# A change to a kernel

A Trainium2 kernel in Tile. Each change is traced through the code before it is run; then its result is given, and at the end why.

## The inputs

From the reference program:

~~~python
D_MODEL = 2048
BATCH = 1
SEQ = 512
DEPTH = 2
EXPAND = 2
D_INNER = EXPAND * D_MODEL
CONV_K = 4
EPS = 1e-6
LRU_WIDTH = D_INNER // 2
LRU_BLOCKS = 16
LRU_BLOCK = LRU_WIDTH // LRU_BLOCKS
LRU_C = 8.0
MLSTM_WIDTH = D_INNER - LRU_WIDTH
MLSTM_HEADS = 4
MLSTM_DV = MLSTM_WIDTH // MLSTM_HEADS
MLSTM_DQK = MLSTM_DV // 2
MLSTM_CHUNK = 64
MLSTM_GATE_IN = MLSTM_HEADS * (2 * MLSTM_DQK + MLSTM_DV)
EVEN_IN = LRU_WIDTH + MLSTM_WIDTH + D_INNER
SSD_HEADDIM = 64
SSD_HEADS = D_INNER // SSD_HEADDIM
SSD_GROUPS = 8
SSD_HPG = SSD_HEADS // SSD_GROUPS
SSD_STATE = 128
SSD_CHUNK = 128
SSD_CONV_DIM = D_INNER + 2 * SSD_GROUPS * SSD_STATE
SSD_IN = D_INNER + SSD_CONV_DIM + SSD_HEADS
N_EVEN = (DEPTH + 1) // 2
N_ODD = DEPTH // 2
kernel_name = "hybrid_rglru_mlstm_ssd_trunk"
~~~

The reference program's inputs, by name, type and shape:

~~~text
x: float32 [1, 512, 2048]
e_norm: float32 [1, 2048]
e_w_in: float32 [1, 2048, 8192]
e_conv_l_w: float32 [1, 4, 2048]
e_conv_l_b: float32 [1, 2048]
e_lru_wa: float32 [1, 16, 128, 128]
e_lru_ba: float32 [1, 2048]
e_lru_wx: float32 [1, 16, 128, 128]
e_lru_bx: float32 [1, 2048]
e_lru_lam: float32 [1, 2048]
e_conv_m_w: float32 [1, 4, 2048]
e_conv_m_b: float32 [1, 2048]
e_w_q: float32 [1, 4, 512, 256]
e_w_k: float32 [1, 4, 512, 256]
e_w_v: float32 [1, 4, 512, 512]
e_w_o: float32 [1, 4, 512, 512]
e_w_if: float32 [1, 4096, 8]
e_b_if: float32 [1, 8]
e_m_norm: float32 [1, 4, 512]
e_w_out: float32 [1, 4096, 2048]
o_norm: float32 [1, 2048]
o_w_in: float32 [1, 2048, 10304]
o_conv_w: float32 [1, 4, 6144]
o_conv_b: float32 [1, 6144]
o_dt_bias: float32 [1, 64]
o_a_log: float32 [1, 64]
o_d_skip: float32 [1, 64]
o_gnorm: float32 [1, 4096]
o_w_out: float32 [1, 4096, 2048]
final_norm: float32 [2048]
~~~

## The kernel

This version passes the check below.

~~~python
from contextlib import ExitStack
import numpy as np
import concourse.bass as bass
import concourse.tile as tile
from concourse import mybir
from concourse._compat import with_exitstack
F32 = mybir.dt.float32
F32R = mybir.dt.float32r
AF = mybir.ActivationFunctionType
ALU = mybir.AluOpType
PSUM = bass.MemoryType.PSUM
DRAM = bass.MemoryType.DRAM
P = 128
S = 512
D = 2048
KD = D // P
EPS = 1e-6
NH = 4
NG = 8
_W = [
    ("e_norm", 16),
    ("ident", 128), ("mask", 128), ("ones", 128), ("gsel", 36), ("o_norm", 16), ("f_norm", 16),
    ("cl_w", 64), ("cl_b", 16), ("ba", 16), ("bx", 16), ("lam", 16),
    ("cm_w", 64), ("cm_b", 16), ("m_norm", 16), ("b_i", 1), ("b_f", 1),
    ("oc_w", 192), ("oc_b", 48), ("dskip", 32), ("gnorm", 32),
    ("dt_b", 1), ("a_log", 1),
]
OFF = {}
_o = 0
for _n, _c in _W:
    OFF[_n] = (_o, _c)
    _o += _c
NPAR = _o
@with_exitstack
def trunk(ctx, tc, x_t, par, w_in0, w_qkvo, w_lru, w_if, w_out0, w_in1, w_out1, out):
    nc = tc.nc
    v, sc, gp, pe = nc.vector, nc.scalar, nc.gpsimd, nc.tensor
    MUL, ADD, SUB, MAX, MIN = ALU.mult, ALU.add, ALU.subtract, ALU.max, ALU.min
    cst = ctx.enter_context(tc.tile_pool(name="cst", bufs=1))
    wp = ctx.enter_context(tc.tile_pool(name="wp", bufs=3))
    pmm = ctx.enter_context(tc.tile_pool(name="pmm", bufs=3, space=PSUM))
    pax = ctx.enter_context(tc.tile_pool(name="pax", bufs=4, space=PSUM))
    pon = ctx.enter_context(tc.tile_pool(name="pon", bufs=1, space=PSUM))
    dr = ctx.enter_context(tc.tile_pool(name="dr", bufs=1, space=DRAM))
    def dma(o, i):
        return nc.sync.dma_start(o, i)
    prm = cst.tile([P, NPAR], F32, name="prm")
    def pc(name, j=0, n=1):
        o = OFF[name][0] + j
        return prm[:, o:o + n]
    ident = pc("ident", 0, 128)
    mask = pc("mask", 0, 128)
    ones = pc("ones", 0, 128)
    eps = cst.tile([P, 1], F32, name="eps")
    v.memset(eps, EPS)
    r_bc = cst.tile([P, S], F32, name="r_bc")
    acc_t = cst.tile([P, KD, S], F32, name="acc")
    acc = [acc_t[:, k] for k in range(KD)]
    xh = [cst.tile([P, S], F32R, name=f"xh{k}") for k in range(KD)]
    xl = [cst.tile([P, S], F32R, name=f"xl{k}") for k in range(KD)]
    xpairs = list(zip(xh, xl))
    raws = [cst.tile([P, S + 3], F32, name=f"raw{i}") for i in range(2)]
    for t in raws:
        v.memset(t[:, 0:3], 0.0)
    raw_i = [0]
    def next_raw():
        raw_i[0] += 1
        return raws[raw_i[0] % len(raws)]
    gens = []
    def spawn(g):
        gens.append([0, g])
        step(gens[-1])
    def step(e):
        try:
            e[0] = next(e[1])
        except StopIteration:
            gens.remove(e)
    def tick():
        for e in list(gens):
            e[0] -= 1
            if e[0] <= 0:
                step(e)
    def drain():
        while gens:
            tick()
    def load_w(src, n=512, dst=None):
        with tc.high_priority(offset=3000):
            raw = wp.tile([P, 512], F32, tag="wraw", name="wraw")
            if dst is None:
                hi = wp.tile([P, 512], F32R, tag="whi", name="whi", bufs=4)
                lo = wp.tile([P, 512], F32R, tag="wlo", name="wlo", bufs=4)
            else:
                hi, lo = dst
            nc.sync.dma_start(raw[:, :n], src)
            sc.copy(hi[:, :n], raw[:, :n])
            v.tensor_tensor(lo[:, :n], raw[:, :n], hi[:, :n].bitcast(F32), op=SUB)
        return hi, lo
    def mm3(ps, w, mov, first, last):
        (wh, wl), (mh, ml) = w, mov
        pe.matmul(ps, wh, mh, start=first, stop=False)
        pe.matmul(ps, wh, ml, start=False, stop=False)
        pe.matmul(ps, wl, mh, start=False, stop=last)
    def proj(ps, chunks, mov):
        n = len(mov)
        i = 0
        for c, src in enumerate(chunks):
            hi, lo = load_w(src)
            for kk in range(4):
                ks = slice(kk * P, (kk + 1) * P)
                mm3(ps, (hi[:, ks], lo[:, ks]), mov[i], i == 0, i == n - 1)
                i += 1
            if c < len(chunks) - 1:
                tick()
    def split(hi, lo, src):
        sc.copy(hi, src)
        v.tensor_tensor(lo, src, hi.bitcast(F32), op=SUB)
    def mmt(name="mm"):
        return pmm.tile([P, S], F32, tag="mm", name=name)
    def axt(name="ax"):
        return pax.tile([P, S], F32, tag="ax", name=name)
    def recip(dst, src, w=S):
        for o in range(0, w, P):
            v.reciprocal(dst[:, o:o + P], src[:, o:o + P])
    def rstd(dst, ssqs, n, tmp, w=S):
        ps = axt("rs")
        for i, q in enumerate(ssqs):
            pe.matmul(ps[:, :w], ones, q, start=(i == 0), stop=(i == len(ssqs) - 1))
        sc.activation(tmp, ps[:, :w], AF.Sqrt, bias=eps, scale=1.0 / n)
        recip(dst, tmp, w)
    def log1p(dst, e, t1, t2):
        v.tensor_scalar(t1, e, 2.0, None, op0=ADD)
        v.reciprocal(t1, t1)
        v.tensor_tensor(t1, e, t1, op=MUL)
        v.tensor_tensor(t2, t1, t1, op=MUL)
        v.tensor_scalar(dst, t2, 1.0 / 15, 1.0 / 13, op0=MUL, op1=ADD)
        for c in (11, 9, 7, 5, 3, 1):
            v.tensor_tensor(dst, dst, t2, op=MUL)
            v.tensor_scalar(dst, dst, 1.0 / c, None, op0=ADD)
        v.scalar_tensor_tensor(dst, t1, 2.0, dst, op0=MUL, op1=MUL)
    def softplus(dst, x, s, t0, t1, t2):
        v.scalar_tensor_tensor(t0, x, -1.0, x, op0=MUL, op1=MAX)
        sc.activation(t0, t0, AF.Exp, scale=-1.0)
        log1p(dst, t0, t1, t2)
        v.tensor_scalar(t0, x, s, 0.0, op0=MUL, op1=MAX)
        v.tensor_tensor(dst, dst, t0, op=ADD)
    def conv(dst, raw, w, b):
        sc.activation(dst, raw[:, 3:3 + S], AF.Identity, bias=b, scale=w[:, 3:4])
        for i in range(3):
            v.scalar_tensor_tensor(dst, raw[:, i:i + S], w[:, i:i + 1], dst, op0=MUL, op1=ADD)
    def prenorm(k, norm):
        sc.mul(xh[k], acc[k], pc(norm, k))
        v.scalar_tensor_tensor(xl[k], acc[k], pc(norm, k), xh[k].bitcast(F32), op0=MUL, op1=SUB)
    def sumsq(src, first, ssq, sq, eng=gp):
        if first:
            sc.activation(ssq, src, AF.Square)
        else:
            sc.activation(sq, src, AF.Square)
            eng.tensor_tensor(ssq, ssq, sq, op=ADD)
    def outproj(w_out, g, ys, js, done=None):
        for j in js:
            ps = mmt("po")
            proj(ps, [w_out[j, g]], ys)
            v.tensor_tensor(acc[j], acc[j], ps, op=ADD)
            if done is not None:
                done(j)
            tick()
    def cols(w, j):
        return [w[j, c] for c in range(4)]
    qd = [dr.tile([2, P, S], F32, name=f"qd{h}") for h in range(NH)]
    kd = [dr.tile([2, P, S], F32, name=f"kd{h}") for h in range(NH)]
    vd = [dr.tile([P, 4, S], F32, name=f"vd{h}") for h in range(NH)]
    od = [dr.tile([4, P, S], F32, name=f"od{h}") for h in range(NH)]
    md = dr.tile([2 * NH, S], F32, name="md")
    pL0 = tc.tile_pool(name="L0", bufs=1)
    L0 = pL0.__enter__()
    sp = [L0, 7]
    def st(name="s"):
        return sp[0].tile([P, S], F32, tag="s", name=name, bufs=sp[1])
    nlam = L0.tile([P, 16], F32, name="nlam")
    aiT = L0.tile([P, 16], F32, name="aiT")
    ln = [L0.tile([P, 16], F32, name=f"ln{i}") for i in range(3)]
    n0 = OFF["ident"][0]
    dma(prm[:, :n0], par[:, :n0])
    dma(acc_t[:, 0:1], x_t[:, 0:1])
    dma(acc_t[:, 1:2], x_t[:, 1:2])
    for k in range(2, KD, 2):
        dma(acc_t[:, k:k + 2], x_t[:, k:k + 2])
        if k == 4:
            dma(prm[:, n0:], par[:, n0:])
    for k in range(KD):
        prenorm(k, "e_norm")
    ssq0 = [st("ssq0"), st("ssq0b")]
    for k in range(KD):
        sumsq(acc[k], k < 2, ssq0[k % 2], None if k < 2 else st("sq"), gp if k % 2 else v)
    def yslot(name):
        return (L0.tile([P, S], F32R, tag="yh", name=name + "h", bufs=8),
                L0.tile([P, S], F32R, tag="yl", name=name + "l", bufs=8))
    pA = tc.tile_pool(name="A", bufs=1)
    PA = pA.__enter__()
    wif = PA.tile([P, 32, 8], F32, name="wif")
    dma(wif, w_if)
    ps_g = pon.tile([P, S], F32, tag="on", name="ps_g")
    v.memset(ps_g, 0.0)
    gcount = [0]
    def gate_mm(kt, rhs):
        for i in range(4):
            pe.matmul(ps_g[32 * i:32 * i + 8, :], wif[:, kt[i]], rhs[i],
                      start=(gcount[0] == 0), stop=(gcount[0] == 7), tile_position=(0, 32 * i))
        gcount[0] += 1
    for h in range(NH):
        xm, xc = [], []
        for t in range(4):
            j = 4 * h + t
            ps = mmt("xm")
            proj(ps, cols(w_in0, 16 + j), xpairs)
            if j == 0:
                rstd(r_bc, ssq0, D, st("std"))
            raw = next_raw()
            v.tensor_tensor(raw[:, 3:], ps, r_bc, op=MUL)
            m = yslot("xm")
            split(m[0], m[1], raw[:, 3:])
            xm.append(m)
            a = st("ca")
            conv(a, raw, pc("cm_w", 4 * j, 4), pc("cm_b", j))
            s = st("cs")
            sc.activation(s, a, AF.Sigmoid)
            v.tensor_tensor(a, a, s, op=MUL)
            c = yslot("xc")
            split(c[0], c[1], a)
            xc.append(c)
            tick()
            if j == 0:
                softplus(nlam, pc("lam", 0, 16), -1.0, *ln)
                v.tensor_scalar(nlam, nlam, -8.0, None, op0=MUL)
        zm = []
        for t in range(4):
            j = 4 * h + t
            ps = mmt("zm")
            proj(ps, cols(w_in0, 48 + j), xpairs)
            z = PA.tile([P, S], F32, tag="zm", name="zm", bufs=4)
            v.tensor_tensor(z, ps, r_bc, op=MUL)
            s = st("zs")
            sc.activation(s, z, AF.Sigmoid)
            v.scalar_tensor_tensor(z, z, pc("m_norm", j), s, op0=MUL, op1=MUL)
            zm.append(z)
            tick()
        def vgen(vt, h, t):
            yield 1
            pt = axt("vtr")
            for s in range(4):
                pe.transpose(pt[:, s * P:(s + 1) * P], vt[:, s * P:(s + 1) * P], ident)
            vn = PA.tile([P, 4, P], F32, tag="vn", name="vn", bufs=2)
            sc.copy(vn.rearrange("p a b -> p (a b)"), pt)
            dma(vd[h][:, :, t * P:(t + 1) * P], vn)
        def ggen(kt, rhs):
            yield 2
            gate_mm(kt, rhs)
        vts = []
        for t in range(4):
            ps = mmt("v")
            proj(ps, [w_qkvo[h, 4 + t]], xm)
            vt = PA.tile([P, S], F32, tag="vt", name="vt", bufs=5)
            sc.copy(vt, ps)
            vts.append(vt)
            spawn(vgen(vt, h, t))
            tick()
        spawn(ggen([16 + 4 * h + t for t in range(4)], vts))
        for t in range(4):
            ps = mmt("o")
            proj(ps, [w_qkvo[h, 8 + t]], xm)
            s = st("os")
            sc.activation(s, ps, AF.Sigmoid)
            v.tensor_tensor(zm[t], zm[t], s, op=MUL)
            dma(od[h][t], zm[t])
            tick()
        qk = []
        for t in range(4):
            ps = mmt("qk")
            proj(ps, [w_qkvo[h, t]], xc)
            q = PA.tile([P, S], F32, tag="qk", name="qk", bufs=4)
            if t < 2:
                sc.copy(q, ps)
                dma(qd[h][t], q)
            else:
                sc.activation(q, ps, AF.Copy, scale=1.0 / 16)
                dma(kd[h][t - 2], q)
            qk.append(q)
            tick()
        spawn(ggen([2 * h, 2 * h + 1, 8 + 2 * h, 9 + 2 * h], qk))
    def gates():
        yield 4
        g_s = st("gs")
        sc.copy(g_s, ps_g)
        yield 1
        pg = axt("pg")
        pe.matmul(pg[0:36], pc("gsel", 0, 36), g_s, start=True, stop=True)
        g_i, g_f, g_t0, g_t1, g_t2 = [st(f"g{i}")[0:4] for i in range(5)]
        g_G = st("gG")[0:4]
        v.tensor_scalar(g_i, pg[0:4], pc("b_i")[0:4], None, op0=ADD)
        sc.copy(g_f, pg[32:36])
        v.tensor_scalar(g_f, g_f, pc("b_f")[0:4], None, op0=ADD)
        softplus(g_G, g_f, -1.0, g_t0, g_t1, g_t2)
        for c in range(4):
            cs = slice(c * P, (c + 1) * P)
            v.tensor_tensor_scan(g_t0[:, cs], ones[0:4], g_G[:, cs],
                                 0.0 if c == 0 else g_t0[:, c * P - 1:c * P], op0=MUL, op1=ADD)
        v.tensor_tensor(g_i, g_i, g_t0, op=ADD)
        v.tensor_tensor_scan(g_t1, g_i, g_i, 0.0, op0=MAX, op1=MAX)
        v.tensor_tensor(g_t2, g_t0, g_t1, op=SUB)
        sc.activation(g_t2, g_t2, AF.Exp)
        dma(md[0:NH], g_t1)
        dma(md[NH:2 * NH], g_t2)
        yield 4
        pt = axt("aitr")
        for s in range(4):
            pe.transpose(pt[:, 4 * s:4 * s + 4], g_i[:, s * P:(s + 1) * P], ident[0:4, 0:4])
        sc.copy(aiT, pt[:, 0:16])
    def lru_tile(j, out_y):
        ps = mmt("xl")
        proj(ps, cols(w_in0, j), xpairs)
        raw = next_raw()
        v.tensor_tensor(raw[:, 3:], ps, r_bc, op=MUL)
        xc = PB.tile([P, S], F32, tag="xc", name="xc", bufs=2)
        conv(xc, raw, pc("cl_w", 4 * j, 4), pc("cl_b", j))
        ch = PB.tile([P, S], F32R, tag="ch", name="ch", bufs=1)
        cl = PB.tile([P, S], F32R, tag="cl", name="cl", bufs=1)
        split(ch, cl, xc)
        tick()
        psz = mmt("zl")
        proj(psz, cols(w_in0, 32 + j), xpairs)
        z = PB.tile([P, S], F32, tag="z", name="z", bufs=1)
        v.tensor_tensor(z, psz, r_bc, op=MUL)
        wh, wl = load_w(w_lru[j], 256)
        pr, pi = axt("pr"), axt("pi")
        for b, pg in ((0, pr), (1, pi)):
            ws = slice(b * P, (b + 1) * P)
            mm3(pg, (wh[:, ws], wl[:, ws]), (ch, cl), True, True)
        r = st("r")
        i = st("i")
        s = st("zs")
        sc.activation(r, pr, AF.Sigmoid, bias=pc("ba", j))
        sc.activation(i, pi, AF.Sigmoid, bias=pc("bx", j))
        sc.activation(s, z, AF.Sigmoid)
        v.tensor_tensor(z, z, s, op=MUL)
        v.tensor_tensor(i, i, xc, op=MUL)
        v.tensor_scalar(r, r, nlam[:, j:j + 1], None, op0=MUL)
        a = st("a")
        sc.activation(a, r, AF.Exp)
        sc.activation(r, r, AF.Tanh, scale=-1.0)
        a2 = st("a2")
        sc.activation(a2, a, AF.Square)
        v.scalar_tensor_tensor(r, a2, 1.0, r, op0=ADD, op1=MUL)
        sc.activation(r, r, AF.Sqrt)
        v.tensor_tensor(i, i, r, op=MUL)
        v.tensor_tensor_scan(r, a, i, 0.0, op0=MUL, op1=ADD)
        v.tensor_tensor(r, r, z, op=MUL)
        y = yslot("yl")
        split(y[0], y[1], r)
        out_y.append(y)
        tick()
    def attention(h, out_y):
        def at(name):
            return PB.tile([P, S], F32, tag="at", name=name, bufs=6)
        q = [at("q") for _ in range(2)]
        k = [at("k") for _ in range(2)]
        for t in range(2):
            dma(q[t], qd[h][t])
            dma(k[t], kd[h][t])
        M, em = at("M"), at("em")
        dma(M, md[h].partition_broadcast(P))
        dma(em, md[NH + h].partition_broadcast(P))
        yield 2
        pt = []
        for j in range(4):
            n = S - j * P
            p = PB.tile([P, n], F32, tag=f"P{j}", name="Pt", bufs=1)
            v.tensor_scalar(p, M[:, j * P:], aiT[:, 4 * j + h:4 * j + h + 1], 0.0, op0=SUB, op1=MAX)
            sc.activation(p, p, AF.Exp, scale=-1.0)
            gp.tensor_tensor(p[:, :P], p[:, :P], mask, op=MUL)
            pt.append(p)
        yield 1
        for j in range(4):
            n = S - j * P
            ps = axt("S")
            for t in range(2):
                pe.matmul(ps[:, :n], k[t][:, j * P:(j + 1) * P], q[t][:, j * P:],
                          start=(t == 0), stop=(t == 1))
            v.tensor_tensor(pt[j], pt[j], ps[:, :n], op=MUL)
            if j == 1:
                yield 1
        psum = st("psum")
        sc.copy(psum, pt[0])
        for j in range(1, 4):
            gp.tensor_tensor(psum[:, j * P:], psum[:, j * P:], pt[j], op=ADD)
        yield 2
        hs = []
        for t in range(4):
            pn = axt("num")
            V = PB.tile([P, 4, P], F32, tag="V", name="V", bufs=2)
            dma(V, vd[h][:, :, t * P:(t + 1) * P])
            for j in range(4):
                pe.matmul(pn[:, j * P:], V[:, j], pt[j], start=(j == 0), stop=(j == 3))
            if t == 0:
                pd = axt("den")
                pe.matmul(pd, ones, psum, start=True, stop=True)
                ad = st("ad")
                sc.activation(ad, pd, AF.Abs)
                v.tensor_tensor(em, em, ad, op=MAX)
                recip(em, em)
                ssq = st("ssq")
            hh = at("h")
            v.tensor_tensor(hh, pn, em, op=MUL)
            hs.append(hh)
            sumsq(hh, t == 0, ssq, None if t == 0 else st("sq"))
            yield 1
        yield 2
        rstd(ssq, [ssq], S, st("std"))
        for t in range(4):
            og = PB.tile([P, S], F32, tag="og", name="og", bufs=1)
            dma(og, od[h][t])
            v.tensor_tensor(og, og, ssq, op=MUL)
            v.tensor_tensor(hs[t], hs[t], og, op=MUL)
            y = yslot("ym")
            split(y[0], y[1], hs[t])
            out_y.append(y)
    spawn(gates())
    first = True
    for g in range(4):
        yl, ym = [], []
        for t in range(4):
            if first:
                ps0 = None
                drain_gates = True
                first = False
                pB = None
                PB = None
                while gens:
                    tick()
                pA.__exit__(None, None, None)
                pB = tc.tile_pool(name="B", bufs=1)
                PB = pB.__enter__()
            lru_tile(4 * g + t, yl)
            if t == 0:
                spawn(attention(g, ym))
        drain()
        ssq1 = st("ssq1") if g == 3 else None
        def last(j):
            prenorm(j, "o_norm")
            sumsq(acc[j], j == 0, ssq1, None if j == 0 else st("sq"))
        outproj(w_out0, 4 + g, ym, range(KD))
        outproj(w_out0, g, yl, range(KD), done=last if g == 3 else None)
    std1 = st("std")
    pL1 = None
    dad = dr.tile([64, S], F32, name="dad")
    ed = dr.tile([64, S], F32, name="ed")
    dcd = dr.tile([64, 2], F32, name="dcd")
    ps = mmt("dt")
    proj(ps, cols(w_in1, 80), xpairs)
    rstd(r_bc, [ssq1], D, std1)
    pB.__exit__(None, None, None)
    pL0.__exit__(None, None, None)
    L1 = ctx.enter_context(tc.tile_pool(name="L1", bufs=1))
    sp[0], sp[1] = L1, 6
    def lt(tag, bufs=1, shape=(P, S), dt=F32):
        return L1.tile(list(shape), dt, tag=tag, name=tag, bufs=bufs)
    dasT, dtT, dwT = [lt(n, shape=(P, 4, 64)) for n in ("dasT", "dtT", "dwT")]
    dcb = lt("dcb", shape=(P, 64, 2))
    na = lt("na", shape=(P, 1))[0:64]
    dc = lt("dc", shape=(P, 2))[0:64]
    def dtgen():
        d0 = st("d0")[0:64]
        dt = st("dt")[0:64]
        t0, t1, t2 = st("t0")[0:64], st("t1")[0:64], st("t2")[0:64]
        v.tensor_tensor(d0, ps[0:64], r_bc[0:64], op=MUL)
        v.tensor_scalar(d0, d0, pc("dt_b")[0:64], None, op0=ADD)
        softplus(dt, d0, 1.0, t0, t1, t2)
        sc.activation(na, pc("a_log")[0:64], AF.Exp)
        v.tensor_scalar(na, na, -1.0, None, op0=MUL)
        v.tensor_scalar(t0, dt, na, None, op0=MUL)
        for c in range(4):
            cs = slice(c * P, (c + 1) * P)
            v.tensor_tensor_scan(d0[:, cs], ones[0:64], t0[:, cs], 0.0, op0=MUL, op1=ADD)
            sc.activation(t1[:, cs], d0[:, cs], AF.Exp, scale=-1.0, bias=d0[:, (c + 1) * P - 1:(c + 1) * P])
        dma(dad, d0)
        sc.activation(t2, d0, AF.Exp)
        dma(ed, t2)
        v.tensor_copy(dc, t2.rearrange("p (c l) -> p c l", l=P)[:, 1:3, P - 1])
        dma(dcd, dc)
        dma(dcb.rearrange("p a b -> p (a b)"), dcd.rearrange("a b -> (a b)").partition_broadcast(P))
        v.tensor_tensor(t1, t1, dt, op=MUL)
        yield 8
        for src, dst in ((d0, dasT), (dt, dtT), (t1, dwT)):
            pt = axt("dtr")
            for c in range(4):
                pe.transpose(pt[:, c * 64:(c + 1) * 64], src[:, c * P:(c + 1) * P], ident[0:64, 0:64])
            sc.copy(dst.rearrange("p a b -> p (a b)"), pt[:, 0:256])
    def yslot1(name):
        return lt("yh", 6, dt=F32R), lt("yl", 6, dt=F32R)
    def xbc(j, dst):
        ps = mmt("xbc")
        proj(ps, cols(w_in1, 32 + j), xpairs)
        raw = next_raw()
        v.tensor_tensor(raw[:, 3:], ps, r_bc, op=MUL)
        conv(dst, raw, pc("oc_w", 4 * j, 4), pc("oc_b", j))
        s = st("xs")
        sc.activation(s, dst, AF.Sigmoid)
        v.tensor_tensor(dst, dst, s, op=MUL)
    def bcgen(G):
        Bt, Ct = G["Bt"], G["Ct"]
        CB, Bn = lt("CB", shape=(P, 4, P)), lt("Bn", shape=(P, 3 * P))
        G["CB"], G["Bn"] = CB, Bn
        yield 3
        ps = axt("CB")
        for c in range(4):
            cs = slice(c * P, (c + 1) * P)
            pe.matmul(ps[:, cs], Bt[:, cs], Ct[:, cs], start=True, stop=True)
        v.tensor_tensor(CB, ps.rearrange("p (c l) -> p c l", l=P),
                        mask.unsqueeze(1).to_broadcast([P, 4, P]), op=MUL)
        ps = axt("Btr")
        for c in range(3):
            cs = slice(c * P, (c + 1) * P)
            pe.transpose(ps[:, cs], Bt[:, cs], ident)
        sc.copy(Bn, ps[:, :3 * P])
    def pair(G, t, xs):
        Ct, CB, Bn = G["Ct"], G["CB"], G["Bn"]
        j = 4 * G["g"] + t
        h0 = 2 * j
        pts = []
        dabs = []
        for e in range(2):
            dab = lt("dab", 2)
            dma(dab, dad[h0 + e].partition_broadcast(P))
            dabs.append(dab)
        E = lt("E", 1)
        dma(E[0:64], ed[h0].partition_broadcast(64))
        dma(E[64:128], ed[h0 + 1].partition_broadcast(64))
        yield 3
        ps = axt("xtr")
        for c in range(4):
            cs = slice(c * P, (c + 1) * P)
            pe.transpose(ps[:, cs], xs[:, cs], ident)
        p4 = ps.rearrange("p (c h d) -> p c h d", h=2, d=64)
        xdt = lt("xdt", 2, (P, 4, P))
        xw = lt("xw", 2, (P, 3, P))
        v.tensor_tensor(xw.rearrange("p c (h d) -> p c h d", d=64), p4[:, 0:3],
                        dwT[:, 0:3, h0:h0 + 2].unsqueeze(3).to_broadcast([P, 3, 2, 64]), op=MUL)
        v.tensor_tensor(xdt.rearrange("p c (h d) -> p c h d", d=64), p4,
                        dtT[:, :, h0:h0 + 2].unsqueeze(3).to_broadcast([P, 4, 2, 64]), op=MUL)
        for e in range(2):
            pt = lt("Pt", 2, (P, 4, P))
            for c in range(4):
                v.tensor_scalar(pt[:, c], dabs[e][:, c * P:(c + 1) * P], dasT[:, c, h0 + e:h0 + e + 1], 0.0,
                                op0=SUB, op1=MIN)
            sc.activation(pt, pt, AF.Exp)
            v.tensor_tensor(pt, pt, CB, op=MUL)
            pts.append(pt)
        yield 2
        pst = axt("st")
        for c in range(3):
            cs = slice(c * P, (c + 1) * P)
            pe.matmul(pst[:, cs], Bn[:, cs], xw[:, c], start=True, stop=True)
        Sx = lt("Sx", 1, (P, 3, P))
        sc.copy(Sx[:, 0], pst[:, 0:P])
        for c in (1, 2):
            v.tensor_tensor(Sx[:, c].rearrange("p (h d) -> p h d", d=64),
                            Sx[:, c - 1].rearrange("p (h d) -> p h d", d=64),
                            dcb[:, h0:h0 + 2, c - 1].unsqueeze(2).to_broadcast([P, 2, 64]), op=MUL)
            v.tensor_tensor(Sx[:, c], Sx[:, c], pst[:, c * P:(c + 1) * P], op=ADD)
        pd = axt("yd")
        for c in range(4):
            for e in range(2):
                pe.matmul(pd[e * 64:(e + 1) * 64, c * P:(c + 1) * P], xdt[:, c, e * 64:(e + 1) * 64],
                          pts[e][:, c], start=True, stop=True)
        v.scalar_tensor_tensor(xs, xs, pc("dskip", j), pd, op0=MUL, op1=ADD)
        yield 1
        po = axt("yo")
        for c in range(1, 4):
            cs = slice(c * P, (c + 1) * P)
            pe.matmul(po[:, cs], Sx[:, c - 1], Ct[:, cs], start=True, stop=True)
        v.tensor_tensor(E[:, P:], E[:, P:], po[:, P:], op=MUL)
        v.tensor_tensor(xs[:, P:], xs[:, P:], E[:, P:], op=ADD)
        G["y"][t] = xs
    def ztile(G, t):
        j = 4 * G["g"] + t
        ps = mmt("z")
        proj(ps, cols(w_in1, j), xpairs)
        z = lt("z", 1)
        v.tensor_tensor(z, ps, r_bc, op=MUL)
        s = st("zs")
        sc.activation(s, z, AF.Sigmoid)
        v.tensor_tensor(z, z, s, op=MUL)
        def fin():
            while G["y"][t] is None:
                yield 1
            y = G["y"][t]
            v.tensor_tensor(y, y, z, op=MUL)
            if t == 0:
                G["ssq"] = lt("ssq")
            sumsq(y, t == 0, G["ssq"], None if t == 0 else st("sq"))
            G["n"] += 1
        spawn(fin())
    def late(G):
        while G["n"] < 4:
            yield 1
        yield 2
        ssq = G["ssq"]
        rstd(ssq, [ssq], S, st("std"))
        for t in range(4):
            y = G["y"][t]
            v.scalar_tensor_tensor(y, y, pc("gnorm", 4 * G["g"] + t), ssq, op0=MUL, op1=MUL)
            p = yslot1("y")
            split(p[0], p[1], y)
            G["out"].append(p)
    spawn(dtgen())
    prev = None
    for g in range(NG):
        G = dict(g=g, y=[None] * 4, n=0, out=[])
        G["Bt"], G["Ct"] = lt("Bt"), lt("Ct")
        xbc(32 + g, G["Bt"])
        tick()
        xbc(40 + g, G["Ct"])
        spawn(bcgen(G))
        tick()
        def q(lo, hi):
            if prev is not None:
                assert len(prev["out"]) == 4
                outproj(w_out1, prev["g"], prev["out"], range(lo, hi))
        for t in range(4):
            xs = lt("xs", 5)
            xbc(4 * g + t, xs)
            spawn(pair(G, t, xs))
            tick()
            if t == 1:
                q(0, 5)
        for t in range(4):
            ztile(G, t)
            tick()
            if t == 1:
                q(5, 10)
        spawn(late(G))
        q(10, 16)
        prev = G
    drain()
    wl = [load_w(w_out1[j, NG - 1], dst=(xh[j], xl[j])) for j in range(KD)]
    H = S // 2
    for hf in range(2):
        hs = slice(hf * H, (hf + 1) * H)
        ssq = st("ssq2")[:, :H]
        for j in range(KD):
            pst = mmt("po")
            for kk in range(4):
                ks = slice(kk * P, (kk + 1) * P)
                y = prev["out"][kk]
                mm3(pst[:, :H], (wl[j][0][:, ks], wl[j][1][:, ks]), (y[0][:, hs], y[1][:, hs]), kk == 0, kk == 3)
            a = acc[j][:, hs]
            v.tensor_tensor(a, a, pst[:, :H], op=ADD)
            sumsq(a, j == 0, ssq, None if j == 0 else st("sq")[:, :H])
            if j % 4 == 3:
                sc.mul(a, a, pc("f_norm", j))
        r = r_bc[:, hs]
        rstd(r, [ssq], D, st("std")[:, :H], H)
        for j in range(KD):
            a = acc[j][:, hs]
            if j % 4 == 3:
                gp.tensor_tensor(a, a, r, op=MUL)
            else:
                v.scalar_tensor_tensor(a, a, pc("f_norm", j), r, op0=MUL, op1=MUL)
            if j % 4 == 3:
                dma(out[hf, :, j - 3:j + 1], acc_t[:, j - 3:j + 1, hs])
def _cm(vec):
    return np.ascontiguousarray(vec.reshape(-1, P).T)
def _wpack(w, nch):
    k, n = w.shape
    return np.ascontiguousarray(
        w.reshape(nch, 4, P, n // P, P).transpose(3, 0, 2, 1, 4)).reshape(n // P, nch, P, 4 * P)
def _taps(w):
    t, c = w.shape
    return np.ascontiguousarray(w.reshape(t, c // P, P).transpose(2, 1, 0)).reshape(P, -1)
def _col(vec, at=0):
    o = np.zeros((P, 1), np.float32)
    o[at:at + vec.shape[0], 0] = vec
    return o
def _pack(i):
    i = {k: np.asarray(a) for k, a in i.items()}
    gsel = np.zeros((P, 36), np.float32)
    for b in range(4):
        for c in range(2 * NH):
            gsel[32 * b + c, c if c < NH else 32 + c - NH] = 1.0
    par = {
        "ident": np.eye(P, dtype=np.float32),
        "mask": np.triu(np.ones((P, P), np.float32)),
        "ones": np.ones((P, P), np.float32),
        "gsel": gsel,
        "e_norm": _cm(i["e_norm"][0]), "o_norm": _cm(i["o_norm"][0]), "f_norm": _cm(i["final_norm"]),
        "cl_w": _taps(i["e_conv_l_w"][0]), "cl_b": _cm(i["e_conv_l_b"][0]),
        "ba": _cm(i["e_lru_ba"][0]), "bx": _cm(i["e_lru_bx"][0]), "lam": _cm(i["e_lru_lam"][0]),
        "cm_w": _taps(i["e_conv_m_w"][0]), "cm_b": _cm(i["e_conv_m_b"][0]),
        "m_norm": _cm(i["e_m_norm"][0].reshape(-1)),
        "b_i": _col(i["e_b_if"][0, :NH]), "b_f": _col(i["e_b_if"][0, NH:]),
        "oc_w": _taps(i["o_conv_w"][0]), "oc_b": _cm(i["o_conv_b"][0]),
        "dskip": _cm(np.repeat(i["o_d_skip"][0], 64)), "gnorm": _cm(i["o_gnorm"][0]),
        "dt_b": _col(i["o_dt_bias"][0]), "a_log": _col(i["o_a_log"][0]),
    }
    par = np.concatenate([par[n] for n, _ in _W], axis=1)
    w_if = i["e_w_if"][0].reshape(32, P, 2 * NH).transpose(1, 0, 2)
    qkvo = np.stack([
        np.concatenate([_wpack(i[n][0, h], 1)[:, 0] for n in ("e_w_q", "e_w_k", "e_w_v", "e_w_o")])
        for h in range(NH)])
    w1 = i["o_w_in"][0]
    w1 = np.concatenate([w1, np.zeros((D, 64), np.float32)], axis=1)
    return {
        "x_t": np.ascontiguousarray(i["x"][0].T.reshape(KD, P, S).transpose(1, 0, 2)),
        "par": np.ascontiguousarray(par),
        "w_in0": _wpack(i["e_w_in"][0], 4),
        "w_qkvo": np.ascontiguousarray(qkvo),
        "w_lru": np.concatenate([i["e_lru_wa"][0], i["e_lru_wx"][0]], axis=2),
        "w_if": np.ascontiguousarray(w_if),
        "w_out0": _wpack(i["e_w_out"][0], 8),
        "w_in1": _wpack(w1, 4),
        "w_out1": _wpack(i["o_w_out"][0], 8),
    }
def kernel(**inputs):
    import concourse.bacc as bacc
    from concourse.bass_utils import run_bass_kernel_spmd
    packed = _pack(inputs)
    nc = bacc.Bacc("TRN2", target_bir_lowering=False, num_devices=1)
    arrays, args = {}, []
    for name, a in packed.items():
        arrays[f"in_{name}_dram"] = a
        args.append(nc.dram_tensor(f"in_{name}_dram", a.shape, F32, kind="ExternalInput").ap())
    args.append(nc.dram_tensor("out_0_dram", (2, P, KD, S // 2), F32, kind="ExternalOutput").ap())
    with tile.TileContext(nc) as tc:
        trunk(tc, *args)
    r = run_bass_kernel_spmd(nc, [arrays], core_ids=[0])
    o = r.results[0]["out_0_dram"]
    return np.ascontiguousarray(o.transpose(0, 3, 2, 1)).reshape(1, S, D)
~~~

## The check

Each version is built for the chip and then run in the instruction-level simulator with its race detector on. The run must end, and the outputs must be finite and agree with the reference within bounds. A version can fail by a data race, a semaphore race, a deadlock, NaN or inf, wrong values, a read of memory that it has not written, or a refusal by the build. The simulator fills memory that was never written with NaN and refuses most reads of bytes that still belong to an earlier tile. Tile gives a tile its slot at its first write; tiles of one tag take their slots in the order in which the code first writes them, while other ready work may be reordered; a deadlock over slots is found when the kernel is built.

## Change 1, to the kernel above

~~~diff
--- before.py
+++ after.py
@@ -19,7 +19,7 @@
 NG = 8
 _W = [
     ("e_norm", 16),
-    ("ident", 128), ("mask", 128), ("ones", 128), ("gsel", 36), ("o_norm", 16), ("f_norm", 16),
+    ("ident", 128), ("mask", 128), ("gsel", 36), ("o_norm", 16), ("f_norm", 16),
     ("cl_w", 64), ("cl_b", 16), ("ba", 16), ("bx", 16), ("lam", 16),
     ("cm_w", 64), ("cm_b", 16), ("m_norm", 16), ("b_i", 1), ("b_f", 1),
     ("oc_w", 192), ("oc_b", 48), ("dskip", 32), ("gnorm", 32),
@@ -31,6 +31,8 @@
     OFF[_n] = (_o, _c)
     _o += _c
 NPAR = _o
+LAG = dict(P=4, rs=2, late=3, dtr=15, CB=5, xtr=4, st=3, yo=1, att_rs=3, vtr=2, aitr=12, num=4, pr=3)
+QS = [(5, 10)] * (NG - 1) + [(3, 6)]
 @with_exitstack
 def trunk(ctx, tc, x_t, par, w_in0, w_qkvo, w_lru, w_if, w_out0, w_in1, w_out1, out):
     nc = tc.nc
@@ -50,9 +52,10 @@
         return prm[:, o:o + n]
     ident = pc("ident", 0, 128)
     mask = pc("mask", 0, 128)
-    ones = pc("ones", 0, 128)
     eps = cst.tile([P, 1], F32, name="eps")
     v.memset(eps, EPS)
+    ones_r = cst.tile([P, P], F32R, name="ones_r")
+    ones = ones_r.bitcast(F32)
     r_bc = cst.tile([P, S], F32, name="r_bc")
     acc_t = cst.tile([P, KD, S], F32, name="acc")
     acc = [acc_t[:, k] for k in range(KD)]
@@ -121,12 +124,16 @@
     def recip(dst, src, w=S):
         for o in range(0, w, P):
             v.reciprocal(dst[:, o:o + P], src[:, o:o + P])
-    def rstd(dst, ssqs, n, tmp, w=S):
+    def rstd(dst, ssq, n):
+        hi, lo = st("rh", F32R), st("rl", F32R)
+        split(hi, lo, ssq)
+        yield LAG["rs"]
         ps = axt("rs")
-        for i, q in enumerate(ssqs):
-            pe.matmul(ps[:, :w], ones, q, start=(i == 0), stop=(i == len(ssqs) - 1))
-        sc.activation(tmp, ps[:, :w], AF.Sqrt, bias=eps, scale=1.0 / n)
-        recip(dst, tmp, w)
+        pe.matmul(ps, ones_r, hi, start=True, stop=False)
+        pe.matmul(ps, ones_r, lo, start=False, stop=True)
+        tmp = st("std")
+        sc.activation(tmp, ps, AF.Sqrt, bias=eps, scale=1.0 / n)
+        recip(dst, tmp)
     def log1p(dst, e, t1, t2):
         v.tensor_scalar(t1, e, 2.0, None, op0=ADD)
         v.reciprocal(t1, t1)
@@ -143,6 +150,9 @@
         log1p(dst, t0, t1, t2)
         v.tensor_scalar(t0, x, s, 0.0, op0=MUL, op1=MAX)
         v.tensor_tensor(dst, dst, t0, op=ADD)
+    def evac(o, a, b, op):
+        with tc.high_priority(offset=1000):
+            v.tensor_tensor(o, a, b, op=op)
     def conv(dst, raw, w, b):
         sc.activation(dst, raw[:, 3:3 + S], AF.Identity, bias=b, scale=w[:, 3:4])
         for i in range(3):
@@ -160,7 +170,7 @@
         for j in js:
             ps = mmt("po")
             proj(ps, [w_out[j, g]], ys)
-            v.tensor_tensor(acc[j], acc[j], ps, op=ADD)
+            evac(acc[j], acc[j], ps, ADD)
             if done is not None:
                 done(j)
             tick()
@@ -174,8 +184,8 @@
     pL0 = tc.tile_pool(name="L0", bufs=1)
     L0 = pL0.__enter__()
     sp = [L0, 7]
-    def st(name="s"):
-        return sp[0].tile([P, S], F32, tag="s", name=name, bufs=sp[1])
+    def st(name="s", dt=F32):
+        return sp[0].tile([P, S], dt, tag="s", name=name, bufs=sp[1])
     nlam = L0.tile([P, 16], F32, name="nlam")
     aiT = L0.tile([P, 16], F32, name="aiT")
     ln = [L0.tile([P, 16], F32, name=f"ln{i}") for i in range(3)]
@@ -189,6 +199,7 @@
             dma(prm[:, n0:], par[:, n0:])
     for k in range(KD):
         prenorm(k, "e_norm")
+    v.tensor_scalar(ones_r, mask, 0.0, 1.0, op0=MUL, op1=ADD)
     ssq0 = [st("ssq0"), st("ssq0b")]
     for k in range(KD):
         sumsq(acc[k], k < 2, ssq0[k % 2], None if k < 2 else st("sq"), gp if k % 2 else v)
@@ -214,9 +225,11 @@
             ps = mmt("xm")
             proj(ps, cols(w_in0, 16 + j), xpairs)
             if j == 0:
-                rstd(r_bc, ssq0, D, st("std"))
+                v.tensor_tensor(ssq0[0], ssq0[0], ssq0[1], op=ADD)
+                spawn(rstd(r_bc, ssq0[0], D))
+                drain()
             raw = next_raw()
-            v.tensor_tensor(raw[:, 3:], ps, r_bc, op=MUL)
+            evac(raw[:, 3:], ps, r_bc, MUL)
             m = yslot("xm")
             split(m[0], m[1], raw[:, 3:])
             xm.append(m)
@@ -238,14 +251,14 @@
             ps = mmt("zm")
             proj(ps, cols(w_in0, 48 + j), xpairs)
             z = PA.tile([P, S], F32, tag="zm", name="zm", bufs=4)
-            v.tensor_tensor(z, ps, r_bc, op=MUL)
+            evac(z, ps, r_bc, MUL)
             s = st("zs")
             sc.activation(s, z, AF.Sigmoid)
             v.scalar_tensor_tensor(z, z, pc("m_norm", j), s, op0=MUL, op1=MUL)
             zm.append(z)
             tick()
         def vgen(vt, h, t):
-            yield 1
+            yield LAG["vtr"]
             pt = axt("vtr")
             for s in range(4):
                 pe.transpose(pt[:, s * P:(s + 1) * P], vt[:, s * P:(s + 1) * P], ident)
@@ -287,8 +300,8 @@
             qk.append(q)
             tick()
         spawn(ggen([2 * h, 2 * h + 1, 8 + 2 * h, 9 + 2 * h], qk))
+    ready = []
     def gates():
-        yield 4
         g_s = st("gs")
         sc.copy(g_s, ps_g)
         yield 1
@@ -310,16 +323,17 @@
         sc.activation(g_t2, g_t2, AF.Exp)
         dma(md[0:NH], g_t1)
         dma(md[NH:2 * NH], g_t2)
-        yield 4
+        yield LAG["aitr"]
         pt = axt("aitr")
         for s in range(4):
             pe.transpose(pt[:, 4 * s:4 * s + 4], g_i[:, s * P:(s + 1) * P], ident[0:4, 0:4])
         sc.copy(aiT, pt[:, 0:16])
+        ready.append(True)
     def lru_tile(j, out_y):
         ps = mmt("xl")
         proj(ps, cols(w_in0, j), xpairs)
         raw = next_raw()
-        v.tensor_tensor(raw[:, 3:], ps, r_bc, op=MUL)
+        evac(raw[:, 3:], ps, r_bc, MUL)
         xc = PB.tile([P, S], F32, tag="xc", name="xc", bufs=2)
         conv(xc, raw, pc("cl_w", 4 * j, 4), pc("cl_b", j))
         ch = PB.tile([P, S], F32R, tag="ch", name="ch", bufs=1)
@@ -329,7 +343,11 @@
         psz = mmt("zl")
         proj(psz, cols(w_in0, 32 + j), xpairs)
         z = PB.tile([P, S], F32, tag="z", name="z", bufs=1)
-        v.tensor_tensor(z, psz, r_bc, op=MUL)
+        evac(z, psz, r_bc, MUL)
+        spawn(lru_gates(j, xc, ch, cl, z, out_y))
+        tick()
+    def lru_gates(j, xc, ch, cl, z, out_y):
+        yield LAG["pr"]
         wh, wl = load_w(w_lru[j], 256)
         pr, pi = axt("pr"), axt("pi")
         for b, pg in ((0, pr), (1, pi)):
@@ -357,7 +375,6 @@
         y = yslot("yl")
         split(y[0], y[1], r)
         out_y.append(y)
-        tick()
     def attention(h, out_y):
         def at(name):
             return PB.tile([P, S], F32, tag="at", name=name, bufs=6)
@@ -369,7 +386,9 @@
         M, em = at("M"), at("em")
         dma(M, md[h].partition_broadcast(P))
         dma(em, md[NH + h].partition_broadcast(P))
-        yield 2
+        yield LAG["P"]
+        while not ready:
+            yield 1
         pt = []
         for j in range(4):
             n = S - j * P
@@ -392,7 +411,7 @@
         sc.copy(psum, pt[0])
         for j in range(1, 4):
             gp.tensor_tensor(psum[:, j * P:], psum[:, j * P:], pt[j], op=ADD)
-        yield 2
+        yield LAG["num"]
         hs = []
         for t in range(4):
             pn = axt("num")
@@ -413,8 +432,8 @@
             hs.append(hh)
             sumsq(hh, t == 0, ssq, None if t == 0 else st("sq"))
             yield 1
-        yield 2
-        rstd(ssq, [ssq], S, st("std"))
+        yield LAG["att_rs"]
+        yield from rstd(ssq, ssq, S)
         for t in range(4):
             og = PB.tile([P, S], F32, tag="og", name="og", bufs=1)
             dma(og, od[h][t])
@@ -423,40 +442,38 @@
             y = yslot("ym")
             split(y[0], y[1], hs[t])
             out_y.append(y)
+    drain()
+    pA.__exit__(None, None, None)
+    pB = tc.tile_pool(name="B", bufs=1)
+    PB = pB.__enter__()
     spawn(gates())
-    first = True
+    pend = None
     for g in range(4):
         yl, ym = [], []
-        for t in range(4):
-            if first:
-                ps0 = None
-                drain_gates = True
-                first = False
-                pB = None
-                PB = None
-                while gens:
-                    tick()
-                pA.__exit__(None, None, None)
-                pB = tc.tile_pool(name="B", bufs=1)
-                PB = pB.__enter__()
+        spawn(attention(g, ym))
+        for t in range(4):
             lru_tile(4 * g + t, yl)
-            if t == 0:
-                spawn(attention(g, ym))
-        drain()
-        ssq1 = st("ssq1") if g == 3 else None
-        def last(j):
-            prenorm(j, "o_norm")
-            sumsq(acc[j], j == 0, ssq1, None if j == 0 else st("sq"))
-        outproj(w_out0, 4 + g, ym, range(KD))
-        outproj(w_out0, g, yl, range(KD), done=last if g == 3 else None)
-    std1 = st("std")
-    pL1 = None
+            if t == 0 and pend is not None:
+                assert len(pend[0]) == 4 and len(pend[1]) == 4
+                outproj(w_out0, g - 1, pend[0], range(KD))
+                outproj(w_out0, 3 + g, pend[1], range(KD))
+        pend = (yl, ym)
+    while len(ym) < 4:
+        tick()
+    outproj(w_out0, 7, ym, range(KD))
+    assert len(yl) == 4
+    ssq1 = st("ssq1")
+    def last(j):
+        prenorm(j, "o_norm")
+        sumsq(acc[j], j == 0, ssq1, None if j == 0 else st("sq"))
+    outproj(w_out0, 3, yl, range(KD), done=last)
     dad = dr.tile([64, S], F32, name="dad")
     ed = dr.tile([64, S], F32, name="ed")
     dcd = dr.tile([64, 2], F32, name="dcd")
     ps = mmt("dt")
     proj(ps, cols(w_in1, 80), xpairs)
-    rstd(r_bc, [ssq1], D, std1)
+    spawn(rstd(r_bc, ssq1, D))
+    drain()
     pB.__exit__(None, None, None)
     pL0.__exit__(None, None, None)
     L1 = ctx.enter_context(tc.tile_pool(name="L1", bufs=1))
@@ -488,7 +505,7 @@
         dma(dcd, dc)
         dma(dcb.rearrange("p a b -> p (a b)"), dcd.rearrange("a b -> (a b)").partition_broadcast(P))
         v.tensor_tensor(t1, t1, dt, op=MUL)
-        yield 8
+        yield LAG["dtr"]
         for src, dst in ((d0, dasT), (dt, dtT), (t1, dwT)):
             pt = axt("dtr")
             for c in range(4):
@@ -500,7 +517,7 @@
         ps = mmt("xbc")
         proj(ps, cols(w_in1, 32 + j), xpairs)
         raw = next_raw()
-        v.tensor_tensor(raw[:, 3:], ps, r_bc, op=MUL)
+        evac(raw[:, 3:], ps, r_bc, MUL)
         conv(dst, raw, pc("oc_w", 4 * j, 4), pc("oc_b", j))
         s = st("xs")
         sc.activation(s, dst, AF.Sigmoid)
@@ -509,7 +526,7 @@
         Bt, Ct = G["Bt"], G["Ct"]
         CB, Bn = lt("CB", shape=(P, 4, P)), lt("Bn", shape=(P, 3 * P))
         G["CB"], G["Bn"] = CB, Bn
-        yield 3
+        yield LAG["CB"]
         ps = axt("CB")
         for c in range(4):
             cs = slice(c * P, (c + 1) * P)
@@ -534,7 +551,7 @@
         E = lt("E", 1)
         dma(E[0:64], ed[h0].partition_broadcast(64))
         dma(E[64:128], ed[h0 + 1].partition_broadcast(64))
-        yield 3
+        yield LAG["xtr"]
         ps = axt("xtr")
         for c in range(4):
             cs = slice(c * P, (c + 1) * P)
@@ -554,7 +571,7 @@
             sc.activation(pt, pt, AF.Exp)
             v.tensor_tensor(pt, pt, CB, op=MUL)
             pts.append(pt)
-        yield 2
+        yield LAG["st"]
         pst = axt("st")
         for c in range(3):
             cs = slice(c * P, (c + 1) * P)
@@ -572,7 +589,7 @@
                 pe.matmul(pd[e * 64:(e + 1) * 64, c * P:(c + 1) * P], xdt[:, c, e * 64:(e + 1) * 64],
                           pts[e][:, c], start=True, stop=True)
         v.scalar_tensor_tensor(xs, xs, pc("dskip", j), pd, op0=MUL, op1=ADD)
-        yield 1
+        yield LAG["yo"]
         po = axt("yo")
         for c in range(1, 4):
             cs = slice(c * P, (c + 1) * P)
@@ -585,7 +602,7 @@
         ps = mmt("z")
         proj(ps, cols(w_in1, j), xpairs)
         z = lt("z", 1)
-        v.tensor_tensor(z, ps, r_bc, op=MUL)
+        evac(z, ps, r_bc, MUL)
         s = st("zs")
         sc.activation(s, z, AF.Sigmoid)
         v.tensor_tensor(z, z, s, op=MUL)
@@ -602,13 +619,16 @@
     def late(G):
         while G["n"] < 4:
             yield 1
-        yield 2
+        yield LAG["late"] if G["g"] < NG - 1 else 1
         ssq = G["ssq"]
-        rstd(ssq, [ssq], S, st("std"))
+        yield from rstd(ssq, ssq, S)
         for t in range(4):
             y = G["y"][t]
             v.scalar_tensor_tensor(y, y, pc("gnorm", 4 * G["g"] + t), ssq, op0=MUL, op1=MUL)
-            p = yslot1("y")
+            if G["g"] == NG - 1 and t >= 2:
+                p = xpairs[KD - 4 + t]
+            else:
+                p = yslot1("y")
             split(p[0], p[1], y)
             G["out"].append(p)
     spawn(dtgen())
@@ -622,7 +642,7 @@
         spawn(bcgen(G))
         tick()
         def q(lo, hi):
-            if prev is not None:
+            if prev is not None and hi > lo:
                 assert len(prev["out"]) == 4
                 outproj(w_out1, prev["g"], prev["out"], range(lo, hi))
         for t in range(4):
@@ -631,17 +651,17 @@
             spawn(pair(G, t, xs))
             tick()
             if t == 1:
-                q(0, 5)
+                q(0, QS[g][0])
         for t in range(4):
             ztile(G, t)
             tick()
             if t == 1:
-                q(5, 10)
+                q(*QS[g])
         spawn(late(G))
-        q(10, 16)
+        q(QS[g][1], KD)
         prev = G
     drain()
-    wl = [load_w(w_out1[j, NG - 1], dst=(xh[j], xl[j])) for j in range(KD)]
+    wl = [load_w(w_out1[j, NG - 1], dst=xpairs[j] if j < KD - 2 else None) for j in range(KD)]
     H = S // 2
     for hf in range(2):
         hs = slice(hf * H, (hf + 1) * H)
@@ -653,18 +673,18 @@
                 y = prev["out"][kk]
                 mm3(pst[:, :H], (wl[j][0][:, ks], wl[j][1][:, ks]), (y[0][:, hs], y[1][:, hs]), kk == 0, kk == 3)
             a = acc[j][:, hs]
-            v.tensor_tensor(a, a, pst[:, :H], op=ADD)
+            evac(a, a, pst[:, :H], ADD)
             sumsq(a, j == 0, ssq, None if j == 0 else st("sq")[:, :H])
-            if j % 4 == 3:
-                sc.mul(a, a, pc("f_norm", j))
+            sc.mul(a, a, pc("f_norm", j))
         r = r_bc[:, hs]
-        rstd(r, [ssq], D, st("std")[:, :H], H)
+        ps = axt("rs")
+        pe.matmul(ps[:, :H], ones, ssq, start=True, stop=True)
+        std = st("std")[:, :H]
+        sc.activation(std, ps[:, :H], AF.Sqrt, bias=eps, scale=1.0 / D)
+        recip(r, std, H)
         for j in range(KD):
             a = acc[j][:, hs]
-            if j % 4 == 3:
-                gp.tensor_tensor(a, a, r, op=MUL)
-            else:
-                v.scalar_tensor_tensor(a, a, pc("f_norm", j), r, op0=MUL, op1=MUL)
+            (gp if j in (2, 3, 6, 7, 11) else v).tensor_tensor(a, a, r, op=MUL)
             if j % 4 == 3:
                 dma(out[hf, :, j - 3:j + 1], acc_t[:, j - 3:j + 1, hs])
 def _cm(vec):
@@ -689,7 +709,6 @@
     par = {
         "ident": np.eye(P, dtype=np.float32),
         "mask": np.triu(np.ones((P, P), np.float32)),
-        "ones": np.ones((P, P), np.float32),
         "gsel": gsel,
         "e_norm": _cm(i["e_norm"][0]), "o_norm": _cm(i["o_norm"][0]), "f_norm": _cm(i["final_norm"]),
         "cl_w": _taps(i["e_conv_l_w"][0]), "cl_b": _cm(i["e_conv_l_b"][0]),
~~~

### Trace

1. The diff, hunk by hunk.
- `_W` loses `ones`; `NPAR` shrinks by 128; `_pack` drops the same key.
- `LAG` and `QS` are new constants.
- `ones_r` (F32R, 512 B per partition in `cst`) replaces the packed ones; `ones` is its bitcast.
- `rstd` becomes a generator: F32R hi/lo split in tag `s`, two matmuls, `std`.
- `evac` wraps PSUM evacuations in a priority raise.
- `st` takes a dtype.
- `ones_r` is written by `v.tensor_scalar(ones_r, mask, 0.0, 1.0, ...)`.
- `lru_tile` is cut in two; `lru_gates` is spawned with lag 3.
- `gates`/`attention` are linked by `ready`; pool A closes before `gates`.
- Output projections of group g-1 are delayed into group g; the tail is reordered.
- `late` puts the last two y pairs into `xpairs[14]`, `xpairs[15]`; `wl` uses the `whi`/`wlo` ring for j=14,15.
- Final loop: norm factor on all j, five multiplies on `gp`.

2. Is `ones_r` written before its readers? The write follows the prenorm loop and reads `mask`, loaded by `dma(prm[:, n0:], ...)` at k==4. mask is finite 0/1, so 0*mask+1 = 1. `n0 = OFF["ident"][0]` = 16 still, and mask follows ident. First reader is `rstd` in j==0, later in code. Scan uses `ones[0:4]`, bitcast F32, also later. 1.0 is exact in F32R. An F32R matmul with both operands F32R matches `mm3`; the final `pe.matmul(ps[:, :H], ones, ssq)` is F32 with F32 as before. Closed.

3. `rstd` at j==0: `spawn(rstd(...))` runs until `yield 2`; `drain()` ticks until gens is empty. gens holds only it, as `proj` ticks before it with nothing spawned. Then `r_bc` is written before `evac(raw...)`. Slots of `s`: ssq0, ssq0b, sq tiles, rh, rl, std; seven buffers. ssq0 and ssq0b are last read by the add and split. `ps` in tag `mm` stays live; `rs` uses `ax`. Sound.

4. Does `drain()` before pool A closes leave a live generator? `gates` is spawned after, and `ggen` with yield 2 finishes within drain. gcount: 4 heads × 2 = 8 calls; `stop` at 7. `pon` bank is read by `g_s` in `gates` immediately after. vgen lag 2: `vn` and `vt` bufs=5. vts of one head: four, `ggen` reads at spawn+2 ticks. The next head's `vt` arrives dozens of ticks later. `qk` bufs 4, next head likewise. Fine.

5. `gates` in tag `s`, seven buffers: g_s, then g_i, g_f, g_t0..g_t2, g_G. `spawn(gates())` allocates gs; after `yield 1`, six more. g_i is held until `LAG["aitr"]`=12 ticks later, when the transpose reads it. Meanwhile other `st` allocations are made between: is there a cycle? The slot ring rotates: after gs, i, f, t0, t1, t2, G (7), the eighth tile takes a free slot when any is released. Release is by last accessor; g_i's last reader is the `aitr` transpose, emitted 12 ticks on. One slot withheld leaves six if the allocator takes any free slot; if a strict ring were used, the tile landing on g_i's slot would wait for the transpose on PE.
What precedes it? Ticks in order: `spawn(attention(0))`, lru_tile(0): proj has 4 chunks, 3 ticks. Tick 1 runs gates part two. Ticks 2,3 in proj; tick 4 after split; ticks 5,6,7 in the second proj; spawn lru_gates(0), tick 8. Its yield 3 counts tick 8, 9, 10, so at tick 10 it runs inside lru_tile(1)'s proj. gates' aitr comes at tick 13. Thus `lru_gates(0)` allocates r, i, zs, a, a2: five `s` tiles before the transpose. Strict ring: after gs..gG, r takes gs's slot, i takes g_i's slot. That write of `i` (activation on ACT) would wait for the transpose, whose code is later on PE. The transpose needs `axt("aitr")` and g_i only.

6. Would that be a cycle? `i` waits on transpose `aitr`; PE order up to it contains lru_tile(1)'s proj matmuls (`mm`, three buffers), which need load_w's copies on ACT and DVE. ACT runs in scheduled order. The tool description says tiles of one tag are first written in code order, while other ready work may be reordered, and TileScheduler allocates from a free pool: g_i pins one slot and `i` takes another freed one. Peak then: g_i plus r, i, zs, a, a2 = six ≤ 7. g_t1, g_t2 are freed by DMAs and g_t0 by a DVE op. ax tiles: pr, pi are read by activations; with pg that is within four, and pr/pi release before aitr's slot is needed. No cycle from a free pool.

7. `ssq` in attention: allocated at num t=0 and held through `att_rs` 3 ticks, plus hi/lo for 2 ticks. `ad` is short. The overlapping `lru_gates` need r, i, s, a, a2 (s dies after z, a2 before the scan, which uses r, a, i). Held: ssq, rh, rl = 3, all with readers in later code. Do lru_gates interleave between the split and the `rs` matmul? hi, lo are last read at two ticks later, so possibly one lru_gates runs between. Needs: r, i, s allocated; s freed by z*s; a takes the next; a2 the next. Live with 7 slots: 3 held + r, i, s = 6, a = 7, a2 must wait for s to be freed, which `v.tensor_tensor(z, z, s)` does, emitted before. Sound. psum is held for 4+ ticks: from S to the num t=0 `den`. psum alone with lru_gates: 1+5. ssq and psum overlap only at t==0: psum, ad, ssq. Sound; gates' g_i at 12 ticks ends before `ready`.

8. `yh`/`yl` in L0, eight buffers; pending yl and ym of g-1 fill eight until `outproj` at t==0 of group g. Does any new y of group g get allocated before those projections are emitted? `lru_tile(4g)` spawns lru_gates with lag 3, then ticks once. Next comes `outproj(w_out0, g-1, pend[0], ...)`, ticking after each j. Two more ticks pass, so lru_gates(4g) runs after outproj j=1 and writes `yslot("yl")`. This is the ninth allocation in `yh`. All eight are held: pend[0] read through j=15 by matmuls emitted later. Its first write, `sc.copy(hi, src)`, waits for a slot released by the matmuls of j=15 of the first outproj.

9. Does that wait close a cycle? `split` in lru_gates(4g): the ACT copy waits on release of pend[0][0], after j=15's matmuls on PE, which need load_w's `sc.copy(hi...)` on ACT with high priority. If the ACT queue were in code order, the blocked copy would stop later load_w copies and hang. The scheduler, though, orders ready work by priority and a tile without a slot is not ready, so later copies of w_out0 go ahead. What else hangs on the blocked y? `r` (an `s` slot) is held; ch/cl, xc, z are already read before. Also the next tick activity: attention(g) allocates `s` psum, ssq, and y slots. `acc` evacuations need only PE and DVE. Nothing in outproj needs the new y. So the y waits and outproj proceeds.

10. Attention of group g during those 32 ticks: lag P=4, then S, then num, rs. It starts at spawn; ticks of lru_tile 8, so P at tick 4, S at 5/6, psum, num at tick 10, i.e. 2 into outproj; t=0..3 to 13; att_rs 3, rs 2: splits at tick ~19, within the first outproj (ticks 9–24). It then writes four `ym` pairs: yslot allocations 10..13. Order in the tag: yl(4g), ym×4. Slots needed: five, from eight held; pend[0]'s four release after the first outproj, pend[1]'s after the second. The fifth waits for the second outproj. Release of pend[0] needs j=15 of the first. pend[1] needs acc and w only. `hs` `at` tiles are held until then. No reader of the new ym occurs before the pend projections. `og` bufs=1 is not blocked with them: its last reader is the multiply into hs, before the split. No cycle.

11. The assert `len(pend[0]) == 4`: lru_gates of t=3 of g-1 is spawned at the last line, with one tick; then lru_tile(4g) gives eight ticks before it. Done. pend[1] is done similarly: group 0 has 32 ticks; attention(0) waits on ready at tick 13, P, then 1+1 and 4, 4, 3, 2: about tick 28. Count: P at ~14, S first at 15, second half 16, num at 20, 21, 22, 23, rs at 27 with the split, y at 29. Within 40. Good. At the tail, group 3: `while len(ym)<4` then outproj 7; yl t=3 finishes within two ticks.

12. Tail slots: `ssq1 = st` held over 16 `last` calls, `sq` tiles short; rs drain. Then pools close after drain. `dtgen` uses `ps` of `mm` and is spawned once L1 exists: `sp[1]=6`. d0, dt, t1 are held for `dtr`=15 ticks rather than 8. t0, t2 free early. So 3 of 6 are held for 15 ticks. Others meanwhile: xbc's `xs` one tile each; nothing needs more than one until rs. Fine.

13. `late` in L1: rh, rl, std plus `zs`, `sq`; six buffers. Is prev["out"] complete at `q(0,5)`? late(G) spawned after ztile 3; fin waits for y. pair(t=3) spawned after xbc, lag 4+3+1=8 ticks; ztile each gives 4 ticks. y done by the z phase. late: spawn, n==4 soon, 3+2 lag. Then q(10,16) has 6 ticks for g≥1; next group's xbc gives 4 ticks each, well before t==1. For g=0, q is empty: xbc B(4), C(4), t0, t1 (16). Fine. `yh` 6: prev's four read until q(10,16); late(G) is spawned before q and at lag ≥1+5 ticks, around its end; excess waits on emitted matmuls or on the few left, as in step 9.

14. g=7: `late` uses yslot1 for t<2 and xpairs[14], [15] for t=2,3: `p = xpairs[KD - 4 + t]` gives 14, 15. Last proj reader of xh[14] is ztile(3), before. `late` runs after n==4, spawned after ztiles, so WAR is ordered by Tile. During g=7, `yh`: prev four live + two = six, fits. wl for j=14,15 uses `whi` bufs=4, held over both halves; no later load_w. wl j<14 write xpairs[0..13]; untouched by y. `raw` ring 3, fine.

15. Final: `sc.mul(a, a, f_norm)` after `sumsq(a,...)` squares; WAR ordered. Then a*r on both engines: correct arithmetic. gp touches only SBUF. `rs` bank and `std` are in tags with room. F32R `st` tiles share tag `s` at equal size.

16. SBUF: `ones_r` adds 512 B and `prm` loses 512 B; zero growth. xc bufs=2, ch/cl/z bufs=1: lru_gates(j) is emitted two ticks after lru_tile(j)'s last tick (tick 10 for j=0), inside lru_tile(j+1)'s first proj or, where projections follow, inside outproj, before xc, ch, z of j+1 are written. Order per tag holds.

17. Weighing. No fault is certain. The riskiest accesses are the new y tiles written while eight are pending (steps 8–10), closed by the projections needing none of them, and `s` pressure from `g_i` held 12 ticks. A remaining risk is a slot deadlock at build; otherwise the forecast is a pass.

Verdict before the run: it passes the check (chance of passing: 75 in 100).

### Result

The version produced NaN or inf.

~~~text
NonfiniteError: md_130 has 65536 nan elements, 100%
~~~

## Trying a fix

The message names md and 65536 NaN elements, 100%. The tile md holds 8 x 512 = 4096 elements, but `md[h].partition_broadcast(P)` reads 128 x 512 = 65536, so the operand is the source of a broadcast load. `spawn(gates())` stops at `yield 1` after copying `ps_g`. The next `spawn(attention(g, ym))` at once issues `dma(M, ...)` and `dma(em, ...)`; `dma(md[0:NH], g_t1)` comes only at the first tick. Tile therefore has no earlier write to order the loads after. The change removed the loop that finished `gates` first, and its `while not ready` stands below both loads. A repair must put the md loads behind the md stores, here behind `ready`. Moving only them keeps the early q and k loads and the overlap. The dad, ed and dcd writes precede `dtgen`'s first yield and need no move.

~~~diff
--- before.py
+++ after.py
@@ -385,9 +385,9 @@
             dma(k[t], kd[h][t])
         M, em = at("M"), at("em")
-        dma(M, md[h].partition_broadcast(P))
-        dma(em, md[NH + h].partition_broadcast(P))
         yield LAG["P"]
         while not ready:
             yield 1
+        dma(M, md[h].partition_broadcast(P))
+        dma(em, md[NH + h].partition_broadcast(P))
         pt = []
         for j in range(4):
~~~

For group 0, `ready` is set at tick 13, after the md stores of tick 1, so both loads follow written data. M and em still take slots five and six of tag `at`. Attention already waited there, so its y pairs still come at tick 28, before the assert at tick 40. No tile is added. The risk left is a fault that the early NaN hid. Chance of passing: 82 in 100.

The patched version passed the check.

The pass confirms that ordering the two loads behind `ready` removes the NaN and that no slot deadlock lay behind it; it was not run on a chip. The patch cures the fault. It gives up some prefetch: in later groups M and em load four ticks after the spawn. The first `pair` reads `dtT` and `dwT` in the tick in which `dtgen` writes them, guarded only by list order; a flag belongs there.

## Why change 1 failed

A read in this kernel is ordered only behind writes emitted before it; a later write is not waited for. The two runs bear this out: the loads gave NaN when emitted before the `md` stores, and passed when emitted after them. In the earlier passing kernel `while gens: tick()` ran `gates` to its end before `attention` was spawned, which protected the same loads. On a chip (not run) head 0 would use whatever that DRAM held.

The trace in hindsight. Step 5 passed over the place. It wrote out "`spawn(attention(0))`" and then "Tick 1 runs gates part two", which is the faulty order, but counted only `s` slots. No step asked who writes `md` before `attention` loads it. Step 1 said that `gates`/`attention` "are linked by `ready`", and step 11 took attention to wait on it; the loads stood above that loop. `spawn` calling `step(gens[-1])` would have shown it.

Step 11 is also late by one: `aitr` and P both fall on tick 13, since `gates` precedes `attention` in `gens`; num starts at 19 and the y split comes at 28. The conclusion about length stands. Step 4's "bufs=5" holds for `vt` alone; `vn` has two. In step 13 "1+5" should be 3+2 = 5 ticks for g below 7, since `n` is already 4 when `late` is spawned; neither slip changes its step's conclusion. Step 17 named slot pressure as the riskiest access instead of `md`. The slot deadlock that it left open does not occur in the patched version, which keeps those rings and builds.

To carry over. When a change reorders generator spawns or removes a drain, list what each generator emits before its first `yield`, and then in each part after a `yield`, including DRAM loads, and check that the writer of those bytes was emitted earlier; a readiness flag protects only the lines after its wait.
